# A change to a kernel

A Trainium2 kernel in raw Bass. Each change is traced through the code before it is run; then its result is given, and at the end why.

## The inputs

From the reference program:

~~~python
D_MODEL = 1024
BATCH = 1
SEQ = 1024
DEPTH = 2
DEC_BATCH = 8
DEC_SEQ = 4
PAST_LEN = 512
PAGE_SIZE = 128
N_MIXERS = 2
N_ATTN_LAYERS = (DEPTH + 1) // 2
N_CONV_LAYERS = DEPTH // 2
N_HEADS = 16
HEAD_DIM = D_MODEL // N_HEADS
N_KV_HEADS = 4
ROT_DIM = HEAD_DIM // 4
ROPE_THETA = 500000.0
IDX_HEADS = 8
IDX_DIM = 64
TOPK_MAX = 256
Q_BLOCK = 128
CONV_WIDTH = 3
D_FF = -(-8 * D_MODEL // (3 * 256)) * 256
EPS = 1e-6
Q_COLS = N_HEADS * HEAD_DIM
KV_COLS = N_KV_HEADS * HEAD_DIM
IQ_COLS = IDX_HEADS * IDX_DIM
ATTN_IN = Q_COLS + 2 * KV_COLS + IQ_COLS + IDX_DIM + IDX_HEADS
kernel_name = "dsa_shortconv_adaln_hybrid_step"
_drawn_inputs = setup_inputs
def setup_inputs(seed: int = 0) -> dict:
    key = jax.random.key(seed)
    ks = jax.random.split(key, 24)
    n_pages = PAST_LEN // PAGE_SIZE
    n_phys = (5 * DEC_BATCH * n_pages + 3) // 4
    def nrm(k, shape, scale=1.0):
        return scale * jax.random.normal(k, shape, jnp.float32)
    page_table = jax.random.permutation(ks[8], n_phys)[:DEC_BATCH * n_pages]
    page_table = page_table.reshape(DEC_BATCH, n_pages).astype(jnp.int32)
    return {
        "x_prompt": nrm(ks[0], (BATCH, SEQ, D_MODEL)),
        "x_sample": nrm(ks[1], (DEC_BATCH, DEC_SEQ, D_MODEL)),
        "c_prompt": nrm(ks[2], (BATCH, D_MODEL)),
        "c_sample": nrm(ks[3], (DEC_BATCH, D_MODEL)),
        "cache_k": nrm(ks[4], (N_ATTN_LAYERS, n_phys, PAGE_SIZE, N_KV_HEADS, HEAD_DIM)),
        "cache_v": nrm(ks[5], (N_ATTN_LAYERS, n_phys, PAGE_SIZE, N_KV_HEADS, HEAD_DIM)),
        "cache_kidx": nrm(ks[6], (N_ATTN_LAYERS, n_phys, PAGE_SIZE, IDX_DIM)),
        "state_conv": nrm(ks[7], (N_CONV_LAYERS, DEC_BATCH, CONV_WIDTH - 1, D_MODEL)),
        "page_table": page_table,
        "ada_w": nrm(ks[9], (DEPTH, D_MODEL, 6 * D_MODEL), 0.5 * D_MODEL ** -0.5),
        "ada_b": nrm(ks[10], (DEPTH, 6 * D_MODEL), 0.02),
        "norm1_g": 1.0 + nrm(ks[11], (DEPTH, D_MODEL), 0.02),
        "norm2_g": 1.0 + nrm(ks[12], (DEPTH, D_MODEL), 0.02),
        "final_g": 1.0 + nrm(ks[13], (D_MODEL,), 0.02),
        "attn_w_in": nrm(ks[14], (N_ATTN_LAYERS, D_MODEL, ATTN_IN), D_MODEL ** -0.5),
        "attn_w_out": nrm(ks[15], (N_ATTN_LAYERS, Q_COLS, D_MODEL), Q_COLS ** -0.5),
        "conv_w_in": nrm(ks[16], (N_CONV_LAYERS, D_MODEL, 3 * D_MODEL), D_MODEL ** -0.5),
        "conv_k": nrm(ks[17], (N_CONV_LAYERS, CONV_WIDTH, D_MODEL), CONV_WIDTH ** -0.5),
        "conv_w_out": nrm(ks[18], (N_CONV_LAYERS, D_MODEL, D_MODEL), D_MODEL ** -0.5),
        "ffn_w_gu": nrm(ks[19], (DEPTH, D_MODEL, 2 * D_FF), D_MODEL ** -0.5),
        "ffn_w_down": nrm(ks[20], (DEPTH, D_FF, D_MODEL), D_FF ** -0.5),
    }
def setup_inputs(seed=0):
    import zlib
    import numpy as np
    out = dict(_drawn_inputs(seed))
    spreads = {}
    factors = {'norm2_g': 6.551, 'final_g': 2.712, 'state_conv': 2.874}
    for name, (base, spread) in spreads.items():
        noise = np.random.default_rng([zlib.crc32(name.encode()), seed]).standard_normal(out[name].shape)
        drawn = base * np.exp(spread * noise) if base else spread * noise
        out[name] = __import__('jax').numpy.asarray(drawn.astype(out[name].dtype))
    for name, factor in factors.items():
        out[name] = (out[name] * factor).astype(out[name].dtype)
    return out
~~~

## The kernel

This version passes the check below. Parts that the changes do not touch are left out, as marked.

~~~python
from contextlib import ExitStack
import concourse.bass as bass
from concourse import mybir
F32 = mybir.dt.float32
F32R = mybir.dt.float32r
BF16 = mybir.dt.bfloat16
I32 = mybir.dt.int32
ACT = mybir.ActivationFunctionType
ALU = mybir.AluOpType
AX_X = mybir.AxisListType.X
P = 128
D = 1024
KT = D // P
SEQ = 1024
NB = 8
DS = 4
NS = NB * DS
T = SEQ + NS
NCH = 3
CH = T // NCH
# ... lines 21 to 34 left out
WR = 4
# ... lines 36 to 40 left out
SEG = {}
# ... lines 42 to 45 left out
UP0 = {}
_at = 0
for _name, _n in (("proj", N_PROJ), ("ffn0", N_FFN), ("conv", N_CONV), ("ffn1", N_FFN)):
    UP0[_name] = _at
    _at += _n
MM0 = {"proj": 0, "ffn0": 54, "conv": 54 + 6 * FT, "ffn1": 54 + 6 * FT + 9 * KT}
IT0 = {"out": 0, "ffn0": 3 * KT, "conv": 3 * KT + 3 * FT, "ffn1": 6 * KT + 3 * FT}
CK0 = {"out": 0, "ffn0": KT // 2, "conv": KT // 2 + FT // 2, "ffn1": KT + FT // 2}
def program(nc, x_prompt, x_sample, c_prompt, c_sample, cache_k, cache_v, cache_kidx, state_conv, page_table,
            ada_w, ada_b, norm1_g, norm2_g, final_g, attn_w_in, attn_w_out, conv_w_in, conv_k, conv_w_out,
            ffn_w_gu, ffn_w_down, k_ident, k_rot, k_cos, k_sin, k_causal, k_causal_s, k_bitf, k_biti,
            k_rep_i, k_sel_i, k_head, k_rep_a,
            y_prompt, y_sample, k_prompt, v_prompt, ki_prompt, conv_prompt, k_sample, v_sample, ki_sample,
            conv_sample):
    y_scr = nc.dram_tensor("y_scratch", [P, KT, T], F32, kind="Internal").ap()
    q_scr = nc.dram_tensor("q_scratch", [P, 12, T], F32, kind="Internal").ap()
    with ExitStack() as ctx:
        def sem(name):
            return ctx.enter_context(nc.semaphore(name))
        def sb(name, shape, dt=F32):
            return ctx.enter_context(nc.sbuf_tensor(name, shape, dt))
        def layout(*specs):
            with ExitStack() as inner:
                return [inner.enter_context(nc.sbuf_tensor(n, s, d)) for n, s, d in specs]
        ident = sb("ident", [P, P])
        rotm = sb("rotm", [P, P])
        ones = sb("ones", [P, P])
        vc = sb("vc", [P, 168])
        vec_b = vc[:, 0:96]
        vec_g = sb("vec_g", [P, 64])
        cT = vc[:, 96:168]
        uc = vc[:, 0:144].rearrange("p (k c) -> p k c", k=KT)
        sT = sb("sT", [P, KT, 2 * NB])
        mod = sb("mod", [P, 96, 9])
        gsc = sb("gsc", [P, 4, KT, 9])
        wraw = sb("wraw", [P, WR, KT, P])
        uhi = sb("uhi", [P, WR, KT, P], F32R)
        ulo = sb("ulo", [P, WR, KT, P], F32R)
        (y, hhi, hlo, draw, dhi, dlo, ahi, alo, sg, af, ssum, rstd, tsm, ub) = layout(
            ("y", [P, KT, T], F32), ("hhi", [P, KT, T], F32R), ("hlo", [P, KT, T], F32R),
# ... lines 86 to 93 stand in the diff
            ("psg", [P, 2, CH], F32), ("paf", [P, 2, CH], F32), ("pss", [P, CH], F32), ("prs", [P, CH], F32),
            ("qc_r", [P, 2, CH], F32), ("qst", [P, 3, CH], F32))
        (qiT, s_all, oT, Pb, PT, o_tok, cm, qcur, _3, _4, _5, _6, kiB, junk, qstage, s_smp, bv) = layout(
            ("qiT", [P, 4, T], F32), ("s_all", [P, 4224], F32), ("oT", [P, KT, T], F32), ("Pb", [P, 4, SEQ], F32),
            ("PT", [P, 2, SEQ], F32), ("o_tok", [P, D], F32), ("cm", [P, SEQ], F32), ("qcur", [P, 2, P], F32),
            ("_3", [P, 2, T], F32), ("_4", [P, T], F32), ("_5", [P, 9, 256], F32), ("_6", [P, 9, 8], F32),
            ("kiB", [P, T], F32), ("junk", [P, 4224 + LS], BF16), ("qstage", [P, KT, P], F32),
            ("s_smp", [P, LS], F32), ("bv", [P, 256], F32))
        (_7, relu, _8, Kr, Vr, xr, KTs, kxT, Ps, PTs, relS, qiS, qS, repa, repi, selis, vnew, qSr) = layout(
            ("_7", [P, KT, T], F32), ("relu", [P, 2, SEQ], F32), ("_8", [P, KT * T - 2 * SEQ], F32),
            ("Kr", [P, NPG, 256], F32), ("Vr", [P, NPG, 256], F32), ("xr", [P, NPG, 64], F32),
            ("KTs", [P, 2, LS], F32), ("kxT", [P, LS], F32), ("Ps", [P, LS], F32), ("PTs", [P, 5, P], F32),
            ("relS", [P, LS], F32), ("qiS", [64, NB, 8, DS], F32), ("qS", [P, KT, NS], F32),
            ("repa", [NS, P], F32), ("repi", [NS, 2, P], F32), ("selis", [P, 2, NS], F32), ("vnew", [DS, 256], F32),
            ("qSr", [P, 2, NB, 4 * DS], F32))
        pb = [ctx.enter_context(nc.psum_tensor(f"bank{i}", [P, 512], F32)) for i in range(0)]
        PS = ctx.enter_context(nc.psum_tensor("PS", [P, 8, 512], F32))
        bank = [PS[:, i, :] for i in range(8)]
        def wide(i):
            return PS[:, i:i + 2, :].rearrange("p b n -> p (b n)")
        vec_loaded, x_loaded, const_loaded = sem("vec_loaded"), sem("x_loaded"), sem("const_loaded")
        vec_mm, vec_rdy, c_rdy = sem("vec_mm"), sem("vec_rdy"), sem("c_rdy")
        xt_mm, x_evac = sem("xt_mm"), sem("x_evac")
        y_spilled, y_back = sem("y_spilled"), sem("y_back")
        w_loaded = [sem(f"w_loaded{i}") for i in range(WR)]
        wq_loaded = [sem(f"wq_loaded{i}") for i in range(WR)]
        d_loaded = [sem(f"d_loaded{i}") for i in range(2)]
        ada_mm, ada_read, gsc_rdy = sem("ada_mm"), sem("ada_read"), sem("gsc_rdy")
        up_hi, up_lo, up_mm = sem("up_hi"), sem("up_lo"), sem("up_mm")
        dn_hi, dn_lo, dn_mm, y_upd, y_tmp = sem("dn_hi"), sem("dn_lo"), sem("dn_mm"), sem("y_upd"), sem("y_tmp")
        silu_rdy, act_f, act_hi, act_lo = sem("silu_rdy"), sem("act_f"), sem("act_hi"), sem("act_lo")
        n_sq, n_add, n_stat, n_ms, n_rt, n_rs = (sem(f"n_{x}") for x in ("sq", "add", "stat", "ms", "rt", "rs"))
        n_t, n_sm, n_h, n_hi, n_lo = (sem(f"n_{x}") for x in ("t", "sm", "h", "hi", "lo"))
        rq_rdy, rot_mm, ts_rdy, qc_rdy, fin_rdy = (sem(x) for x in ("rq_rdy", "rot_mm", "ts_rdy", "qc_rdy", "fin_rdy"))
        q_stored = [sem(f"q_stored{i}") for i in range(3)]
        v_rdy, wi_row, tok_mm, tok_rdy, wi_rdy = (sem(x) for x in ("v_rdy", "wi_row", "tok_mm", "tok_rdy", "wi_rdy"))
        kv_stored = [sem(f"kv_stored{i}") for i in range(2)]
        vs_stored = sem("vs_stored")
        out_stored = sem("out_stored")
        x_part = [sem(f"x_part{i}") for i in range(5)]
        xa_evac, qi_loaded, kib_rdy = sem("xa_evac"), sem("qi_loaded"), sem("kib_rdy")
        ada_stg, ada_turn, mod_rdy = sem("ada_stg"), sem("ada_turn"), sem("mod_rdy")
        att_loaded, page_loaded = sem("att_loaded"), sem("page_loaded")
        qs_rdy, wir_mm, wir_rdy = sem("qs_rdy"), sem("wir_mm"), sem("wir_rdy")
        qsr_rdy = sem("qsr_rdy")
        kx_loaded, kx_mm, kx_rdy, sdot_mm, sdot_rdy, ssc_mm = (sem(x) for x in (
            "kx_loaded", "kx_mm", "kx_rdy", "sdot_mm", "sdot_rdy", "ssc_mm"))
        dot_mm, relu_rdy, score_rdy, sel = sem("dot_mm"), sem("relu_rdy"), sem("score_rdy"), sem("sel")
        mask_s_rdy, mask_rdy = sem("mask_s_rdy"), sem("mask_rdy")
        ks_loaded, vs_loaded, vn_loaded, rep_loaded, qs_loaded = (sem(x) for x in (
            "ks_loaded", "vs_loaded", "vn_loaded", "rep_loaded", "qs_loaded"))
        kst_mm, kst_rdy, ksn_rdy, ss_mm, ss_max, ss_neg, ss_exp, st_mm, st_ev, sv_mm, so_inv, so_rdy, sot_mm, sot_rdy = (
            sem(x) for x in ("kst_mm", "kst_rdy", "ksn_rdy", "ss_mm", "ss_max", "ss_neg", "ss_exp", "st_mm", "st_ev",
                             "sv_mm", "so_inv", "so_rdy", "sot_mm", "sot_rdy"))
        q_loaded, qcur_rdy, s_mm, p_max, p_neg, p_exp, tpa_mm, tpb_mm, eva, evb, pv_mm, r_inv, o_rdy = (
            sem(x) for x in ("q_loaded", "qcur_rdy", "s_mm", "p_max", "p_neg", "p_exp", "tpa_mm", "tpb_mm", "eva",
                             "evb", "pv_mm", "r_inv", "o_rdy"))
        ot_mm, ota, otb = sem("ot_mm"), sem("ota"), sem("otb")
        cv, cu_rdy, fin_mm, fin_ev, co_mm, co_ev = (sem(x) for x in ("cv", "cu_rdy", "fin_mm", "fin_ev", "co_mm", "co_ev"))
        fin_eva = sem("fin_eva")
        def after(eng, s, v):
            if not isinstance(v, int) or v > 0:
                eng.wait_ge(s, v)
        def chunk(n):
            return slice(CH * n, CH * (n + 1))
        def load_w(sp, seg, k, src, per=0, it=None, cols=P, free=None):
            n = SEG[seg] + k
            if free is not None:
                after(sp, *free)
            sp.dma_start(wraw[:, n % WR, :, 0:cols], src).then_inc(w_loaded[n % WR], 16)
        def raw_count(seg, k, per=0, it=None):
            n = SEG[seg] + k
            c = 16 * (n // WR + 1)
            return (n % WR, c if it is None else it * (4 * per) + c)
        def split_hi(act, seg, k, mm_free, per=0, it=None, cols=P):
            u = UP0[seg] + k
            slot, cnt = raw_count(seg, k, per, it)
            act.wait_ge(w_loaded[slot], cnt)
            if seg == "proj" and k < 8:
                act.wait_ge(wq_loaded[slot], 16 * (k // WR + 1))
            after(act, up_mm, mm_free)
            act.activation(uhi[:, u % WR, :, 0:cols], wraw[:, slot, :, 0:cols], ACT.Copy).then_inc(up_hi, 1)
        def split_lo(pool, seg, k, per=0, it=None, cols=P):
            u = UP0[seg] + k
            slot = (SEG[seg] + k) % WR
            after(pool, up_hi, u + 1 if it is None else it * per + u + 1)
            pool.tensor_tensor(ulo[:, u % WR, :, 0:cols], wraw[:, slot, :, 0:cols],
                               uhi[:, u % WR, :, 0:cols].bitcast(F32), ALU.subtract).then_inc(up_lo, 1)
        def product(pe, out, whi, wlo, xhi, xlo, count):
            n = 0
            for kt in range(count):
                for w, x in ((whi, xhi), (whi, xlo), (wlo, xhi)):
                    last = pe.matmul(out, w(kt), x(kt), start=(n == 0), stop=(n == 3 * count - 1))
                    n += 1
            return last
        def up_product(pe, out, slot, n, cols=P):
            return product(pe, out, lambda kt: uhi[:, slot, kt, 0:cols], lambda kt: ulo[:, slot, kt, 0:cols],
                           lambda kt: hhi[:, kt, chunk(n)], lambda kt: hlo[:, kt, chunk(n)], KT)
        def ada_src(m, it=None, per=0):
            return m
        def grp(g, i):
            return g if i is None else i * 2 + g
# ... lines 196 to 219 stand in the diff
            act.activation(mod[:, bass.ds(at, 4), :], bank[5][:, 0:36].rearrange("p (m c) -> p m c", m=4), ACT.Copy)\
                .then_inc(ada_read, 1)
        def dve_bias(dve, m0, m1, groups, count):
            dve.wait_ge(ada_read, groups)
            dve.tensor_tensor(mod[:, m0:m1, :], mod[:, m0:m1, :],
                              vec_b[:, m0:m1].unsqueeze(2).to_broadcast([P, m1 - m0, 9]), ALU.add).then_inc(mod_rdy, 1)
            dve.wait_ge(mod_rdy, count)
        def part(layer, which, ft=None):
            m = 48 * layer + 8 * which
            return mod[:, m:m + 8, :] if ft is None else mod[:, m + ft, :]
        NORM_SG = {0: (psg, paf, pss, prs)}
        def nbufs(q):
            return NORM_SG.get(q, (sg, af, ssum, rstd))
        def act_squares(act, q, n, ft, ready):
            b = nbufs(q)[0]
            k = (3 * q + n) * KT + ft
            ready(act, n, ft)
            after(act, n_add, k - 1)
            act.activation(b[:, k % 2, :], y[:, ft, chunk(n)], ACT.Square).then_inc(n_sq, 1)
        def dve_add(dve, q, n, ft):
            b, _, s, _ = nbufs(q)
            k = (3 * q + n) * KT + ft
            dve.wait_ge(n_sq, k + 1)
            if ft == 0:
                after(dve, n_stat, 3 * q + n)
                dve.tensor_copy(s[:], b[:, k % 2, :]).then_inc(n_add, 1)
            else:
                dve.wait_ge(n_add, k)
                dve.tensor_tensor(s[:], s[:], b[:, k % 2, :], ALU.add).then_inc(n_add, 1)
        def pe_stat(pe, q, n):
            pe.wait_ge(n_add, (3 * q + n + 1) * KT)
            after(pe, n_ms, 3 * q + n)
            pe.matmul(bank[4][:, 0:CH], ones[:], nbufs(q)[2][:], start=True, stop=True).then_inc(n_stat, 1)
        def dve_ms(dve, q, n):
            r = nbufs(q)[3]
            dve.wait_ge(n_stat, 3 * q + n + 1)
            after(dve, n_t, (3 * q + n) * KT)
            dve.tensor_scalar(r[:], bank[4][:, 0:CH], 1.0 / D, EPS, ALU.mult, ALU.add).then_inc(n_ms, 1)
        def act_root(act, q, n):
            r = nbufs(q)[3]
# ... lines 260 to 267 left out
        def dve_norm(dve, q, n, ft):
# ... lines 269 to 276 left out
            if n == 2 and q < 4:
# ... lines 278 to 281 left out
                g = gsc[:, q, ft, 1:9].unsqueeze(2).to_broadcast([P, NB, DS])
                sh = part(lay, pt, ft)[:, 1:9].unsqueeze(2).to_broadcast([P, NB, DS])
# ... lines 284 to 286 left out
        def act_norm(act, q, n, ft):
# ... lines 288 to 297 left out
            act.activation(hhi[:, ft, chunk(n)], a[:, k % 2, :], ACT.Copy).then_inc(n_hi, 1)
# ... lines 299 to 310 left out
        def act_split_d(act, c):
            for b in range(2):
                act.wait_ge(d_loaded[b], c * 16 + 16)
                after(act, dn_mm, c * 24)
                act.activation(dhi[:, b, :], draw[:, b, :], ACT.Copy).then_inc(dn_hi, 1)
# ... lines 316 to 320 left out
        def pe_down(pe, c, items, n, m0=0, m1=KT):
            for m in range(m0, m1):
# ... lines 323 to 328 left out
                product(pe, bank[6 + g % 2][:, 0:CH], lambda kt: dhi[:, kt, m * P:m * P + P],
                        lambda kt: dlo[:, kt, m * P:m * P + P], lambda kt: ahi[:, kt, chunk(n)],
                        lambda kt: alo[:, kt, chunk(n)], 2).then_inc(dn_mm, 1)
        def dve_down(dve, c, gate, n, m):
# ... lines 333 to 342 left out
            dve.tensor_tensor(tsm[:], b[:, PC:CH].rearrange("p (b t) -> p b t", t=DS),
                              gate(m)[:, 1:9].unsqueeze(2).to_broadcast([P, NB, DS]), ALU.mult).then_inc(y_tmp, 1)
            dve.wait_ge(y_tmp, c * 16 + (2 * m + 2))
            dve.tensor_tensor(y[:, m, SEQ:T], y[:, m, SEQ:T], tsm[:].rearrange("p b t -> p (b t)"), ALU.add)\
# ... lines 347 to 380 left out
            dve_ms(dve, q, 0)
            dve_recip(dve, q, 0)
            for m in range(KT):
                dve_down(dve, c, gate, 2, m)
                dve_add(dve, q, 1, m)
                dve_norm(dve, q, 0, m)
            dve_ms(dve, q, 1)
            dve_recip(dve, q, 1)
            for m in range(KT):
                dve_add(dve, q, 2, m)
                dve_norm(dve, q, 1, m)
            dve_ms(dve, q, 2)
            dve_recip(dve, q, 2)
            for m in range(KT):
                dve_norm(dve, q, 2, m)
        def act_final(act, n, ft):
            k = (12 + n) * KT + ft
            act.wait_ge(n_t, k + 1)
            act.activation(y[:, ft, chunk(n)], af[:, k % 2, :], ACT.Copy, scale=vec_g[:, 32 + ft:33 + ft])\
                .then_inc(n_h, 1)
        def sp_start(sp):
            sp.dma_start(ident[:], k_ident).then_inc(const_loaded, 16)
            sp.dma_start(vst[0:96, 0, :], ada_b.rearrange("l (m p) -> (l m) p", p=P)).then_inc(vec_loaded, 16)
            sp.dma_start(vst[0:16, 1, :], norm1_g.rearrange("l (m p) -> (l m) p", p=P)).then_inc(vec_loaded, 16)
            sp.dma_start(vst[16:32, 1, :], norm2_g.rearrange("l (m p) -> (l m) p", p=P)).then_inc(vec_loaded, 16)
            sp.dma_start(vst[32:40, 1, :], final_g.rearrange("(m p) -> m p", p=P)).then_inc(vec_loaded, 16)
            sp.dma_start(vst[40:64, 1, :], conv_k.rearrange("l j (m p) -> (l j m) p", p=P)).then_inc(vec_loaded, 16)
            sp.dma_start(vst[0:8, 2, :], c_prompt.rearrange("b (m p) -> (b m) p", p=P)).then_inc(vec_loaded, 16)
            sp.dma_start(vst[8:72, 2, :], c_sample.rearrange("b (m p) -> (b m) p", p=P)).then_inc(vec_loaded, 16)
            sp.dma_start(stst[0:2 * NB, :], state_conv.rearrange("l b c d -> (l b c) d")).then_inc(vec_loaded, 16)
            xp = x_prompt.rearrange("o (t p) d -> p (o t) d", p=P)
            for i in range(4):
                sp.dma_start(xst[:, 2 * i:2 * i + 2, :], xp[:, 2 * i:2 * i + 2, :]).then_inc(x_part[i], 16)
            sp.dma_start(xst[0:NS, 8, :], x_sample.rearrange("b t d -> (b t) d")).then_inc(x_part[4], 16)
            for k in range(ADA0):
                load_w(sp, "ada0", k, ada_block(k), free=(ada_mm, k - WR + 1))
            sp.dma_start(rotm[:], k_rot).then_inc(const_loaded, 16)
            sp.wait_ge(x_evac, 9)
            sp.wait_ge(xa_evac, 8)
            sp.dma_start(ropeC[:], k_cos).then_inc(const_loaded, 16)
# ... lines 421 to 427 stand in the diff
            pe.transpose(bank[0][:, 0:96], vst[0:96, 0, :], ident[0:96, 0:96])
            pe.transpose(bank[0][:, 96:160], vst[0:64, 1, :], ident[0:64, 0:64])
            pe.transpose(bank[6][:, 0:72], vst[0:72, 2, :], ident[0:72, 0:72]).then_inc(vec_mm, 1)
            for kt in range(KT):
                last = pe.transpose(bank[1][:, 16 * kt:16 * kt + 16], stst[0:2 * NB, kt * P:kt * P + P], ident[0:16, 0:16])
            last.then_inc(vec_mm, 1)
            for tt in range(9):
                w = P if tt < 8 else NS
                if tt == 8:
                    pe.wait_ge(x_part[4], 16)
                elif tt % 2 == 0:
                    pe.wait_ge(x_part[tt // 2], 16)
                after(pe, x_evac, tt - 1)
                after(pe, xa_evac, tt - 1)
                for kt in range(KT):
                    b = bank[2 + 2 * (tt % 2) + (kt // 4 if tt < 8 else 0)]
                    c = (kt % 4) * P if tt < 8 else kt * NS
                    last = pe.transpose(b[:, c:c + w], xst[0:w, tt, kt * P:kt * P + P], ident[0:w, 0:w])
                    if kt % 4 == 3:
                        last.then_inc(xt_mm, 1)
        def dve_start(dve):
            dve.memset(ones[:], 1.0)
            dve.wait_ge(vec_mm, 2)
            dve.tensor_copy(vec_b, bank[0][:, 0:96])
            dve.tensor_copy(vec_g[:], bank[0][:, 96:160])
            dve.tensor_copy(sT[:].rearrange("p k c -> p (k c)"), bank[1][:, 0:P]).then_inc(vec_rdy, 1)
            for tt in range(9):
                dve.wait_ge(xt_mm, 2 * tt + (1 if tt < 8 else 2))
                b = bank[2 + 2 * (tt % 2)]
                if tt < 8:
                    dve.tensor_copy(y[:, 0:4, tt * P:tt * P + P], b.rearrange("p (k t) -> p k t", k=4)).then_inc(x_evac, 1)
                else:
                    dve.tensor_copy(y[:, :, SEQ:T], b[:, 0:KT * NS].rearrange("p (k t) -> p k t", k=KT)).then_inc(x_evac, 1)
        def act_start(act):
            act.wait_ge(vec_mm, 1)
            act.activation(cT, bank[6][:, 0:72], ACT.Silu).then_inc(c_rdy, 1)
            for tt in range(8):
                act.wait_ge(xt_mm, 2 * tt + 2)
                act.activation(y[:, 4:8, tt * P:tt * P + P], bank[3 + 2 * (tt % 2)].rearrange("p (k t) -> p k t", k=4),
                               ACT.Copy).then_inc(xa_evac, 1)
        def x_there(eng, n, ft):
            if n == 0 and ft == 0:
                eng.wait_ge(x_evac, 9)
                eng.wait_ge(xa_evac, 8)
        def dve_gsc(dve, q):
            g0 = (0, 16, 8, 24)[q]
            lay, pt = sh_sc(q)
            dve.scalar_tensor_tensor(out=gsc[:, q], in0=part(lay, pt + 1), scalar=1.0,
                                     in1=vec_g[:, g0:g0 + 8].unsqueeze(2).to_broadcast([P, KT, 9]),
                                     op0=ALU.add, op1=ALU.mult).then_inc(gsc_rdy, 1)
        w_in = attn_w_in[0].rearrange("(c p) n -> p c n", p=P)
        def proj_src(t):
            if t < 8:
                return w_in[:, :, 0:D].rearrange("p c (a g r d) -> p c a g r d", a=2, g=2, r=4)[:, :, t // 4, :, t % 4, :]
            col = 1536 + (t - 8) * P if t < 12 else D + (t - 12) * P if t < 16 else 2048
            return w_in[:, :, col:col + (P if t < 16 else 72)]
        def sp_proj(sp):
            for t in range(N_PROJ):
                if t < WR:
                    load_wq(sp, t, (ada_mm, ADA0 - WR + t + 1))
                elif t < 8:
                    load_wq(sp, t, (up_lo, t - WR + 1))
                else:
                    if t >= WR + 4:
# ... lines 492 to 517 left out
        def load_wq(sp, t, free):
            n = SEG["proj"] + t
            after(sp, *free)
            sp.dma_start(wraw[:, n % WR, :, 0:64], proj_src(t)[:, :, 0, :]).then_inc(w_loaded[n % WR], 16)
            sp.dma_start(wraw[:, n % WR, :, 64:P], proj_src(t)[:, :, 1, :]).then_inc(wq_loaded[n % WR], 16)
# ... lines 523 to 532 left out
        def pe_proj(pe):
# ... lines 534 to 546 left out
            for tt in range(9):
# ... lines 548 to 550 left out
                tok = slice(tt * P, tt * P + w)
                product(pe, bank[m % 3][0:w, 0:256].rearrange("p (s n) -> p s n", s=2),
                        lambda kt: hhi[:, kt, tok], lambda kt: hlo[:, kt, tok],
                        lambda kt: uhi[:, 2:4, kt, :], lambda kt: ulo[:, 2:4, kt, :], KT).then_inc(up_mm, 1)
# ... lines 555 to 566 left out
            for tt in range(9):
# ... lines 568 to 572 left out
                for a in range(2):
                    pe.transpose(b[0:w, a * P:a * P + P], kT[:, a, tt * P:tt * P + w], ident[:])
                pe.transpose(b[0:w, 256:328], kw[0:72, tt * P:tt * P + w], ident[0:72, 0:72]).then_inc(tok_mm, 1)
        def act_proj(act):
            for t in range(4):
                split_hi(act, "proj", t, 0)
            for t in list(range(14)) + [16]:
                rows = P if t < 14 else 72
                for n in range(NCH):
# ... lines 582 to 587 left out
                    act.activation(psg[0:rows, r % 2, :], bank[m % 3][0:rows, 0:CH], ACT.Copy).then_inc(rq_rdy, 1)
# ... lines 589 to 608 left out
            rows = P if t < 14 else 64
            dve.wait_ge(rot_mm, r + 1)
            after(dve, fin_rdy, r - 1)
            dve.tensor_tensor(paf[0:rows, r % 2, :], bank[5 + r % 2][0:rows, 0:CH], ropeS[0:rows, chunk(n)], ALU.mult)\
                .then_inc(ts_rdy, 1)
            dve.wait_ge(qc_rdy, r + 1)
            dve.wait_ge(ts_rdy, r + 1)
            if t < 12:
                after(dve, q_stored[n], 16 * t)
                out = qst[:, n, :]
            else:
                out = kT[:, t - 12, chunk(n)] if t < 14 else kw[0:64, chunk(n)]
            dve.tensor_tensor(out, qc_r[0:rows, r % 2, :], paf[0:rows, r % 2, :], ALU.add).then_inc(fin_rdy, 1)
            if t == 14:
                dve.tensor_copy(kw[64:72, chunk(n)], psg[64:72, r % 2, :]).then_inc(wi_row, 1)
        def pool_proj(pool):
            for t in range(4):
                split_lo(pool, "proj", t)
            for t in range(15):
                rows = P if t < 14 else 64
                for n in range(NCH):
                    r = 3 * t + n
                    pool.wait_ge(rq_rdy, r + 1)
                    after(pool, fin_rdy, r - 1)
                    pool.tensor_tensor(qc_r[0:rows, r % 2, :], psg[0:rows, r % 2, :], ropeC[0:rows, chunk(n)], ALU.mult)\
                        .then_inc(qc_rdy, 1)
                if t + WR < N_PROJ:
                    split_lo(pool, "proj", t + WR, cols=P if t + WR < 16 else 72)
        def pe_norm0(pe):
            pe.wait_ge(c_rdy, 1)
            pe_stat(pe, 0, 0)
            for g in range(ADA0 // 4):
                pe_ada(pe, "ada0", g)
                if g:
                    pe_ada_turn(pe, g - 1, start_stage)
            pe_ada_turn(pe, ADA0 // 4 - 1, start_stage)
            pe_stat(pe, 0, 1)
            pe_stat(pe, 0, 2)
        def act_norm0(act):
            for ft in range(KT):
                act_squares(act, 0, 0, ft, x_there)
            act_root(act, 0, 0)
            act.wait_ge(vec_mm, 2)
            for g in range(ADA0 // 4):
                act_ada_stage(act, g, start_stage)
                if g:
                    act_ada_take(act, g - 1)
            act_ada_take(act, ADA0 // 4 - 1)
            act.wait_ge(gsc_rdy, 1)
            for n in range(2):
                for ft in range(KT):
                    act_squares(act, 0, n + 1, ft, x_there)
                    act_norm(act, 0, n, ft)
                act_root(act, 0, n + 1)
            for ft in range(KT):
                act_norm(act, 0, 2, ft)
        def dve_norm0(dve):
            for ft in range(KT):
                dve_add(dve, 0, 0, ft)
            dve_ms(dve, 0, 0)
            dve_recip(dve, 0, 0)
            dve.wait_ge(vec_rdy, 1)
            dve_bias(dve, 0, ADA0, ADA0 // 4, 1)
            dve_gsc(dve, 0)
            dve.wait_ge(gsc_rdy, 1)
            for n in range(NCH):
                for ft in range(KT):
                    if n < 2:
                        dve_add(dve, 0, n + 1, ft)
                    dve_norm(dve, 0, n, ft)
                if n < 2:
                    dve_ms(dve, 0, n + 1)
                    dve_recip(dve, 0, n + 1)
        def pool_norm_all(pool, q):
            for n in range(NCH):
                for ft in range(KT):
                    pool_norm(pool, q, n, ft)
        G0, G1 = ADA0 // 4, (ADA0 + ADA1) // 4
        def sp_ada1(sp):
            for k in range(WR):
                load_w(sp, "ada1", k, ada_block(ADA0 + k), free=(up_lo, N_PROJ - WR + k + 1))
            for k0, m0, cnt in ((WR, ADA0 + WR, 28), (WR + 28, 48, 48)):
                w = ada_w[m0 // 48].rearrange("(c p) n -> p c n", p=P)
                with sp.Fori(0, cnt // 4) as i:
                    for b in range(4):
                        sp.wait_ge(ada_mm, i * 4 + (ADA0 + k0 - WR + b + 1))
                        sp.dma_start(wraw[:, (SEG["ada1"] + k0 + b) % WR],
# ... lines 696 to 702 stand in the diff
                    pe_ada(pe, "ada1", g + 1, i)
                    pe_ada_turn(pe, g, stage, i)
            pe_ada(pe, "ada1", G1 - 1)
            pe_ada_turn(pe, G1 - 2, stage)
# ... lines 707 to 713 stand in the diff
                    act_ada_stage(act, g + 1, stage, i)
                    act_ada_take(act, g, i)
            act_ada_stage(act, G1 - 1, stage)
            act_ada_take(act, G1 - 2)
            act_ada_take(act, G1 - 1)
        def dve_gains(dve):
            dve_bias(dve, ADA0, ADA0 + ADA1, G1, 2)
            for q in range(1, 4):
                dve_gsc(dve, q)
            dve.wait_ge(gsc_rdy, 4)
        TILES = list(range(2, 8))
        L_OF = {i: P * (i + 1) for i in range(8)}
        S_AT = {}
        at = 0
        for i in TILES:
            S_AT[i] = at
            at += L_OF[i]
        def causal(i):
            return cm[:, SEQ - P - P * i:SEQ - P - P * i + L_OF[i]]
        def score(i):
            return s_all[:, S_AT[i]:S_AT[i] + L_OF[i]]
        bvi = bv[:].bitcast(I32)
        MX, NG, SM, RI = 0, 4, 8, 12
        BITF, BITI, WIR, HM, BS = 32, 64, 100, 104, 192
        def sp_att(sp):
            sp.wait_ge(fin_rdy, 45)
            sp.wait_ge(tok_rdy, 9)
            for b in range(2):
                sp.wait_ge(kv_stored[b], 32 * (5 - b))
            sp.wait_ge(up_mm, 54)
            sp.dma_start(bv[:, BITF:BITF + 32], k_bitf).then_inc(att_loaded, 16)
            sp.dma_start(bvi[:, BITI:BITI + 33], k_biti).then_inc(att_loaded, 16)
            sp.dma_start(bv[:, HM:HM + 8], k_head).then_inc(att_loaded, 16)
            sp.dma_start(bvi[0:1, 152:184], page_table.rearrange("(o b) n -> o (b n)", o=1)).then_inc(page_loaded, 16)
            sp.dma_start(cm[:], k_causal).then_inc(att_loaded, 16)
            sp.dma_start(repi[:], k_rep_i).then_inc(att_loaded, 16)
            sp.dma_start(selis[:], k_sel_i).then_inc(att_loaded, 16)
            sp.dma_start(s_smp[0:NS, :], k_causal_s).then_inc(att_loaded, 16)
            sp.dma_start(qS[:], q_scr[:, 0:8, SEQ:T]).then_inc(qs_loaded, 16)
            sp.wait_ge(page_loaded, 16)
            for b in range(NB):
# ... lines 755 to 761 left out
            for b in range(NB):
# ... lines 763 to 775 left out
            for i in range(8):
                if i:
                    sp.wait_ge(qcur_rdy, 8 * i)
                else:
                    sp.wait_ge(ada_turn, G1)
                sp.dma_start(qstage[:], q_scr[:, 0:8, P * i:P * i + P]).then_inc(q_loaded, 16)
        def pe_index_s(pe):
# ... lines 783 to 788 left out
            for b in range(NB):
# ... lines 790 to 792 left out
                for n in range(NPG):
                    last = pe.transpose(bank[4][0:64, n * P:n * P + P], xr[:, n, :], ident[:])
# ... lines 795 to 802 left out
                if j == 3:
                    pe.wait_ge(sdot_rdy, g + 1)
                    for c in (slice(0, PAST), slice(PAST, LS)):
                        last = pe.matmul(wide(2)[0:NS, c], selis[:, g, :], relS[:, c], start=(g == 0), stop=(g == 1))
                    last.then_inc(ssc_mm, 1)
        def dve_index_s(dve):
# ... lines 809 to 812 left out
            q = qiT[:, :, SEQ:T].rearrange("p j (b t) -> p j b t", t=DS)
# ... lines 814 to 821 left out
            for b in range(NB):
# ... lines 823 to 835 left out
        def cols(L):
            return [slice(c, min(c + 512, L)) for c in range(0, L, 512)]
# ... lines 838 to 876 left out
        def dve_select(dve, entries, first):
# ... lines 878 to 880 left out
            cnt, ge, kk, sig, th, cand, inc = range(7)
# ... lines 882 to 884 left out
            def count(j, threshold):
                s, rows, L, _ = entries[j]
                at = threshold if isinstance(threshold, float) else one(cand, j)[0:rows]
                return dve.tensor_scalar(junk[0:rows, offs[j]:offs[j] + L], s, at, 0.0, ALU.is_ge, ALU.add,
                                         accum_out=one(cnt, j)[0:rows])
# ... lines 890 to 893 left out
            for j, (s, rows, L, k) in enumerate(entries):
                ins = dve.tensor_scalar(one(ge, j), one(cnt, j), float(k), None, ALU.is_ge)
# ... lines 896 to 910 left out
            def small(step, g, i):
                a, b = groups[g]
                if step == 1:
                    signal(dve.tensor_tensor(v(ge, a, b), v(cnt, a, b), v(kk, a, b), ALU.is_ge))
# ... lines 915 to 948 left out
            for j, (s, rows, L, k) in reversed(list(enumerate(entries))):
                c = slice(0, L)
                A, B = relu[0:rows, 0, c], relu[0:rows, 1, c]
                t = one(cand, j)[0:rows]
                n = one(cnt, j)[0:rows]
# ... lines 954 to 963 left out
        def pe_att_s(pe):
            pe.wait_ge(mask_rdy, 1)
            pe.wait_ge(qsr_rdy, 1)
            for b in range(NB):
                pe.wait_ge(ks_loaded, 80 * (b + 1))
                after(pe, kst_rdy, 2 * b)
                for a in range(2):
                    for n in range(NPG):
                        last = pe.transpose(bank[4 + a][:, n * P:n * P + P], Kr[:, n, a * P:a * P + P], ident[:])
                last.then_inc(kst_mm, 1)
                pe.wait_ge(kst_rdy, 2 * b + 2)
                for c in (slice(0, PAST), slice(PAST, LS)):
# ... lines 976 to 983 left out
                for n in range(NPG):
                    pe.transpose(bank[2][:, n * P:n * P + P], Ps[:, n * P:n * P + P], ident[:])
                pe.transpose(bank[3][0:DS, 0:P], Ps[:, PAST:LS], ident[:]).then_inc(st_mm, 1)
# ... lines 987 to 996 left out
                pe.transpose(bank[7][0:64, 0:P], Ps[:, 0:64], ident[:]).then_inc(sot_mm, 1)
                pe.wait_ge(sot_rdy, 2 * b + 2)
        def dve_att_s(dve):
# ... lines 1000 to 1004 left out
            for b in range(NB):
# ... lines 1006 to 1028 left out
        def act_att_s(act):
            for b in range(NB):
# ... lines 1031 to 1052 left out
        def pe_turn(pe, i, hh, r):
# ... lines 1054 to 1058 left out
            for j in range(i + 1):
                last = pe.transpose(bank[4 + j // 4][:, (j % 4) * P:(j % 4) * P + P], Pb[:, hh, j * P:j * P + P], ident[:])
# ... lines 1061 to 1076 left out
        def pe_att(pe):
            for i in range(8):
# ... lines 1079 to 1093 left out
                for ft in range(KT):
                    last = pe.transpose(bank[4 + ft // 4][:, (ft % 4) * P:(ft % 4) * P + P],
                                        o_tok[:, ft * P:ft * P + P], ident[:])
# ... lines 1097 to 1117 left out
        def dve_out(dve, i, hh, r):
# ... lines 1119 to 1126 left out
            o = o_tok[:, 0:D].rearrange("p (x r d) -> p x r d", x=4, r=4)[:, hh]
# ... lines 1128 to 1156 left out
        def act_turned(act, i, hh, r):
# ... lines 1158 to 1161 left out
            act.activation(PT[:, hh % 2, 0:w], bank[4][:, 0:w], ACT.Copy).then_inc(eva, 1)
        def act_att(act):
            for i in range(8):
# ... lines 1165 to 1174 left out
                act.activation(oT[:, 0:4, P * i:P * i + P], bank[4].rearrange("p (k t) -> p k t", k=4), ACT.Copy)\
                    .then_inc(ota, 1)
        def pool_att(pool):
            for i in range(8):
                pool.wait_ge(q_loaded, 16 * (i + 1))
                for a in range(2):
                    after(pool, s_mm, 16 * i - 2 + 2 * a)
                    pool.tensor_copy(qcur[:, a, :], qstage[:, 4 * a, :]).then_inc(qcur_rdy, 1)
                with pool.Fori(1, 4) as r:
                    for a in range(2):
                        pool.wait_ge(s_mm, r * 4 + (16 * i - 2 + 2 * a))
                        pool.tensor_copy(qcur[:, a, :], qstage[:, bass.ds(r + 4 * a, 1), :].rearrange("p o t -> p (o t)"))\
# ... lines 1187 to 1193 left out
        def sp_out(sp):
            for k in range(WR):
                load_w(sp, "ffn0", k, gu_src(0, k), free=(ada_mm, 96 - WR + k + 1))
# ... lines 1197 to 1210 left out
        def act_out(act):
# ... lines 1212 to 1214 left out
            for lc in range(4):
                act_split_d(act, lc)
                after(act, dn_mm, 24 * lc)
                for jj in range(2):
                    for n in range(NCH):
                        act.activation(ahi[:, jj, chunk(n)], oT[:, 2 * lc + jj, chunk(n)], ACT.Copy).then_inc(act_hi, 1)
# ... lines 1221 to 1246 left out
        def sp_ffn(sp, name, layer):
# ... lines 1248 to 1250 left out
            with sp.Fori(0, FT // 2 - 1) as i:
                for k in range(4):
                    n = SEG[name] + 4 + k
                    sp.wait_ge(up_lo, i * 4 + (u0 + k + 1))
                    sp.dma_start(wraw[:, n % WR], gu_src(layer, 4 + k, i)).then_inc(w_loaded[n % WR], 16)
# ... lines 1256 to 1289 left out
        def act_ffn_item(act, name, jj, n, lc=0, i=None):
# ... lines 1291 to 1297 left out
            act.activation(ahi[:, jj, chunk(n)], af[:, p, :], ACT.Copy).then_inc(act_hi, 1)
# ... lines 1299 to 1362 left out
        def conv_src(k):
            ft, b = divmod(k, 3)
            col = (1, 2, 0)[b] * D + ft * P
# ... lines 1366 to 1401 left out
        def act_conv(act):
            for ft in range(KT):
                for n in range(NCH):
# ... lines 1405 to 1409 left out
                    act.activation(sg[:, p, :], bank[2 * p][:, 0:CH], ACT.Copy).then_inc(silu_rdy, 1)
                    act.wait_ge(act_f, f + 1)
                    act.activation(ahi[:, ft % 2, chunk(n)], af[:, p, :], ACT.Copy).then_inc(act_hi, 1)
# ... lines 1413 to 1486 left out
        def pe_end(pe):
            pe.wait_ge(n_add, 15 * KT)
            pe_stat(pe, 4, 2)
            for tt in range(9):
# ... lines 1491 to 1494 left out
                for kt in range(KT):
                    b = bank[2 * (tt % 2) + kt // 4]
                    last = pe.transpose(b[0:w, (kt % 4) * P:(kt % 4) * P + P], y[:, kt, tt * P:tt * P + w], ident[:])
                    if kt % 4 == 3:
# ... lines 1499 to 1501 left out
            for kt in range(KT):
                last = pe.transpose(bank[2 + kt // 4][0:18, (kt % 4) * P:(kt % 4) * P + P], uc[:, kt, :], ident[:])
            last.then_inc(co_mm, 1)
        def dve_end(dve):
            for tt in range(9):
                w = P if tt < 8 else NS
                dve.wait_ge(fin_mm, 2 * tt + 1)
                dve.tensor_copy(xst[0:w, tt, 0:512], bank[2 * (tt % 2)][0:w, :]).then_inc(fin_ev, 1)
            dve.wait_ge(co_mm, 1)
            dve.tensor_copy(stst[0:18, 0:512], bank[2][0:18, :]).then_inc(co_ev, 1)
            dve.tensor_copy(stst[0:18, 512:D], bank[3][0:18, :]).then_inc(co_ev, 1)
        def act_end(act):
            for tt in range(9):
                w = P if tt < 8 else NS
                act.wait_ge(fin_mm, 2 * tt + 2)
                act.activation(xst[0:w, tt, 512:D], bank[2 * (tt % 2) + 1][0:w, :], ACT.Copy).then_inc(fin_eva, 1)
        def sp_end(sp):
            yp = y_prompt.rearrange("o (t p) d -> p (o t) d", p=P)
            for tt in range(9):
# ... lines 1521 to 1523 left out
                sp.dma_start(dst, xst[0:P if tt < 8 else NS, tt, :]).then_inc(out_stored, 16)
            sp.wait_ge(co_ev, 2)
            sp.dma_start(conv_prompt.rearrange("l b c d -> (l b c) d"), stst[0:2, :]).then_inc(out_stored, 16)
            sp.dma_start(conv_sample.rearrange("l b c d -> (l b c) d"), stst[2:18, :]).then_inc(out_stored, 16)
# ... lines 1528 to 1602 left out
def _constants():
    import numpy as np
    pos = np.concatenate([np.arange(SEQ), np.tile(PAST + np.arange(DS), NB)]).astype(np.float32)
    inv = (np.float32(500000.0) ** (-np.arange(0, 16, 2, dtype=np.float32) / np.float32(16))).astype(np.float32)
    ang = (pos[:, None] * inv[None, :]).astype(np.float32)
    cos, sin = np.cos(ang).T, np.sin(ang).T
    C, S, R = np.ones((P, T), np.float32), np.zeros((P, T), np.float32), np.zeros((P, P), np.float32)
# ... lines 1610 to 1619 left out
    row = np.arange(P)
# ... lines 1621 to 1626 left out
    rep_a = np.zeros((NS, NB, P), np.float32)
    for b in range(NB):
# ... lines 1629 to 1637 left out
_OUTS = [(1, SEQ, D), (NB, DS, D), (1, 1, SEQ, 4, 64), (1, 1, SEQ, 4, 64), (1, 1, SEQ, 64), (1, 1, 2, D),
         (1, NB, DS, 4, 64), (1, NB, DS, 4, 64), (1, NB, DS, 64), (1, NB, 2, D)]
# ... lines 1640 to 1656 left out
~~~

## The check

Each version is built for the chip and then run in the instruction-level simulator with its race detector on. The run must end, and the outputs must be finite and agree with the reference within bounds. A version can fail by a data race, a semaphore race, a deadlock, NaN or inf, wrong values, a read of memory that it has not written, or a refusal by the build. The simulator fills memory that was never written with NaN and refuses most reads of bytes that still belong to an earlier tile.

## Change 1, to the kernel above

~~~diff
--- before.py
+++ after.py
@@ -86,8 +86,8 @@
             ("draw", [P, 2, D], F32), ("dhi", [P, 2, D], F32R), ("dlo", [P, 2, D], F32R),
             ("ahi", [P, 2, T], F32R), ("alo", [P, 2, T], F32R), ("sg", [P, 2, CH], F32), ("af", [P, 2, CH], F32),
             ("ssum", [P, CH], F32), ("rstd", [P, CH], F32), ("tsm", [P, NB, DS], F32), ("ub", [P, 2 + SEQ + NB * 6], F32))
-        (_0, xst, vst, stst) = layout(("_0", [P, KT, T], F32), ("xst", [P, 9, D], F32), ("vst", [P, 3, P], F32),
-                                  ("stst", [2 * NB + 2, D], F32))
+        (_0, xst, vst, stst, stg) = layout(("_0", [P, KT, T], F32), ("xst", [P, 9, D], F32), ("vst", [P, 3, P], F32),
+                                  ("stst", [2 * NB + 2, D], F32), ("stg", [P, 2, P], F32))
         (_1, _2, kT, kw, v_tok, wi_tok, ropeC, ropeS, psg, paf, pss, prs, qc_r, qst) = layout(
             ("_1", [P, KT, T], F32), ("_2", [P, 2 * KT, T], F32), ("kT", [P, 2, T], F32), ("kw", [P, T], F32),
             ("v_tok", [P, 9, 256], F32), ("wi_tok", [P, 9, 8], F32), ("ropeC", [P, T], F32), ("ropeS", [P, T], F32),
@@ -196,24 +196,29 @@
         def pe_ada(pe, seg, g, i=None):
             k = 4 * g if seg == "ada0" else 4 * g - ADA0
             after(pe, ada_stg, grp(g - 1, i))
-            for b in range(4):
-                slot, cnt = raw_count(seg, k + b, 8, i)
-                pe.wait_ge(w_loaded[slot], cnt)
-                for kt in range(KT):
-                    last = pe.matmul(bank[6 + g % 2][0:9, P * b:P * b + P], cT[:, kt:72:KT], wraw[:, slot, kt, :],
+            for kt in range(KT):
+                for b in range(4):
+                    slot, cnt = raw_count(seg, k + b, 8, i)
+                    if kt == 0:
+                        pe.wait_ge(w_loaded[slot], cnt)
+                    last = pe.matmul(bank[6 + g % 2][32 * b:32 * b + 9, 0:P], cT[:, kt:72:KT], wraw[:, slot, kt, :],
                                      start=(kt == 0), stop=(kt == KT - 1))
-                last.then_inc(ada_mm, 1)
+                    if kt == KT - 1:
+                        last.then_inc(ada_mm, 1)
         def pe_ada_turn(pe, g, stage, i=None):
             pe.wait_ge(ada_stg, grp(g + 1, i))
             after(pe, ada_read, grp(g, i))
             for b in range(4):
-                last = pe.matmul(bank[5][:, 9 * b:9 * b + 9], stage[0:9, g % 2, P * b:P * b + P], ident[0:9, 0:9],
-                                 start=True, stop=True)
+                q = slice(32 * b, 32 * b + 9)
+                last = pe.matmul(bank[5][:, 9 * b:9 * b + 9], stage[q, g % 2, :], ident[q, q], start=True, stop=True)
             last.then_inc(ada_turn, 1)
         def act_ada_stage(act, g, stage, i=None):
             act.wait_ge(ada_mm, 4 * g + 4 if i is None else i * 8 + (4 * g + 4))
             after(act, ada_turn, grp(g - 1, i))
-            act.activation(stage[0:9, g % 2, :], bank[6 + g % 2][0:9, :], ACT.Copy).then_inc(ada_stg, 1)
+            for b in range(4):
+                q = slice(32 * b, 32 * b + 9)
+                last = act.activation(stage[q, g % 2, :], bank[6 + g % 2][q, 0:P], ACT.Copy)
+            last.then_inc(ada_stg, 1)
         def act_ada_take(act, g, i=None):
             act.wait_ge(ada_turn, grp(g + 1, i))
             at = 4 * g if i is None else i * 8 + 4 * g
@@ -421,7 +426,7 @@
             sp.dma_start(ropeS[:], k_sin).then_inc(const_loaded, 16)
         def ada_block(m):
             return ada_w[m // 48].rearrange("(c p) n -> p c n", p=P)[:, :, (m % 48) * P:(m % 48 + 1) * P]
-        start_stage = stst[:].rearrange("p (a x) -> p a x", a=2)
+        start_stage = stg[:]
         def pe_start(pe):
             pe.wait_ge(vec_loaded, 128)
             pe.wait_ge(const_loaded, 16)
@@ -696,7 +701,7 @@
                                      w[:, :, bass.ds(i * (4 * P) + ((m0 % 48) + b) * P, P)])\
                             .then_inc(w_loaded[(SEG["ada1"] + k0 + b) % WR], 16)
         def pe_ada1(pe):
-            stage = qstage[:].rearrange("p (a x) t -> p a (x t)", a=2)
+            stage = qstage[:, 0:2, :]
             pe_ada(pe, "ada1", G0)
             with pe.Fori(0, (G1 - G0) // 2 - 1) as i:
                 for g in (G0, G0 + 1):
@@ -707,7 +712,7 @@
             pe_ada_turn(pe, G1 - 1, stage)
             pe.wait_ge(ada_read, G1)
         def act_ada1(act):
-            stage = qstage[:].rearrange("p (a x) t -> p a (x t)", a=2)
+            stage = qstage[:, 0:2, :]
             act_ada_stage(act, G0, stage)
             with act.Fori(0, (G1 - G0) // 2 - 1) as i:
                 for g in (G0, G0 + 1):
~~~

### Trace

1. The hunks, in order.
- Layout: adds `stg` `[P, 2, P]` F32 after `stst` in the second overlay.
- `pe_ada`: kt becomes the outer loop. Block b now writes `bank[6 + g % 2][32*b:32*b+9, 0:P]`, and each slot is waited for only at kt 0.
- `pe_ada_turn`: block b reads `stage[q, g % 2, :]` and `ident[q, q]`, q = 32b..32b+8. The output is still `bank[5][:, 9*b:9*b+9]`.
- `act_ada_stage`: four copies, one per q, with one `ada_stg` increment on the last.
- `start_stage` becomes `stg[:]`.
- `pe_ada1` and `act_ada1`: the stage becomes `qstage[:, 0:2, :]`.

2. Place of `stg`, from the overlay base. `_0` is 8·1056·4 = 33792 bytes, `xst` ends at 70656, `vst` at 72192, `stst` at 76288 and `stg` at 77312. The first overlay holds `y` to 33792, `hhi` to 67584 and `hlo` to 101376, so the total does not grow.
Could `hlo` be written over a live `stg`? The overlap is `hlo` elements 2176 to 2431, which is ft 2, columns 64 to 319, chunk 0. In `act_norm0` every `act_ada_take` comes before `act_norm`, and the last take waits for the last `ada_turn`. The printed `hhi` write with `.then_inc(n_hi, 1)` follows on that ACT queue. The low split subtracts that `hhi`; its lines are left out, but the normalization it feeds on also needs `gsc_rdy`, which depends on every `ada_read`. The `stg` reads end first.

3. `qstage` region. Its offset is 137280, and the new stage ends at 138304. The third overlay has `paf` at 134816 to 137632 and `pss` to 139040, so the stage covers a `paf` tail and a `pss` head. The old stage covered 137280 to 141376 on partitions 0 to 8.
Does the wider partition range, up to 104, meet a new accessor? The `paf` writes use `paf[0:rows, ...]` with rows of 128 or 64 in `dve_rope` and all partitions in the first normalization, and the `pss` writes cover all partitions. Each such operation already included partitions 0 to 8, so no instruction newly shares these bytes; columns shrink. At the far end, `sp.wait_ge(ada_turn, G1)` precedes the first load into `qstage`. No new overlap is found.

4. `pe_ada` counts. For g = 0, slots 0 to 3 are awaited at kt 0 as b runs 0 to 3. At kt 7 the four matmuls add one each, so `ada_mm` = 4. For g = 1, load 4 waits for `ada_mm` ≥ 1, load 7 for ≥ 4; all come from group 0. In the loop, `i * 8 + (4 * g + 4)` still matches two groups of four.
Could slot 0 be refilled while another kt reads it? Its increment is on kt 7, its last read, and the Trainium skill's TensorE page says matmuls start and complete in program order. The ring cannot stall, since after the first group of each segment the loads depend only on the group before.

5. Four open accumulation groups in one bank. The order is kt 0 for b 0 to 3 with `start`, then kt 1, through kt 7. Would b = 1's start clear the bits of b = 0? The outputs start at partitions 0, 32, 64 and 96, nine rows each. The Trainium skill's PSUM page gives the zero region as bank × written quadrants and says groups in different quadrants are independent. Different column tiles may share a bank at once on disjoint partitions. All four use K = 128 from partition 0, so they share the row position. This part holds.

6. Reuse of banks 6 and 7. Group g waits for `ada_stg` ≥ g − 1, so group g − 2 has been staged before its bank is written again. Bank 6 first held the `vst` transpose; `pe_norm0` waits for `c_rdy`, incremented by its reader.

7. `act_ada_stage`. The four copies keep the same partitions on both sides, with 128 columns each. Is one increment on the last enough for the first three? ScalarE's queue is strict FIFO, and the increment is on an engine instruction, so it follows the last copy. `after(act, ada_turn, grp(g - 1, i))` protects `stage[..., g % 2, :]` from group g − 2. Every row read by the turn is written here first, under the same name. `ident` is fully loaded, and the diagonal block at 32b is an identity.

8. `pe_ada_turn`, with b by hand. For b = 0, stationary `stage[0:9]` and moving `ident[0:9, 0:9]`, output all 128 partitions of bank 5, columns 0 to 8. For b = 1 the operands start at partition 32, output columns 9 to 17. For b = 2 they start at 64, and for b = 3 at 96, columns 27 to 35. K is 9, so each matmul fits in one 32-row tile, and the four row tiles differ.
Before the change all four started at partition 0. Now rows 0, 32, 64 and 96 are addressed in sequence, with nothing between the matmuls and only `last.then_inc(ada_turn, 1)` at the end.

9. Question: does TensorE's program order keep those four writes apart in bank 5? The skill's PSUM page says different row tiles cannot access the same PSUM bank at the same time, and that software must synchronize them. It reports two such writes raising `PSUM_COLLISION` at four or more fp32 columns; here there are nine. The TensorE page has matmuls in distinct row groups starting about 4 ns apart, so in-order completion does not stop overlap. All outputs cover all four quadrants, so disjoint columns do not help.
The wait for `ada_read` at the head of the turn covers only the reader of the previous group. No wait closes b = 1 against b = 0.

10. Repetition and values. The same sequence occurs for every group, in `pe_norm0` and in `pe_ada1`. Apart from the collision, block b gives `stage[q].T @ I`, the same [128, 9] result in the same columns, so `act_ada_take` would read the right layout.

11. Weighing. Space, semaphore counts, column-tile accumulation and staging all hold. The one open fault is in the turn: four matmuls from different row tiles write bank 5 with nothing between them, first met at group 0. Whether the simulator's detector enforces this between two TensorE instructions is not shown, which leaves a real chance of passing. The forecast is a PSUM bank conflict in `pe_ada_turn`.

Verdict before the run: it fails with a data race (chance of passing: 42 in 100).

### Result

The version failed with a data race.

~~~text
PsumBankConflict: PSUM bank conflict (core 0): PE WRITE(PS) and the earlier PE WRITE(PS) both use PSUM bank 5, partitions 0-31, and nothing orders them: the earlier instruction is PE instruction #149 and engine PE is only synchronized with PE instructions through #116. PSUM collision: two Tensor Engine matmuls from different row tiles (stationary operands at SBUF partitions 0 and 32, tiling mode 32x128) write the same PSUM bank quadrant (partitions 0-127 and 0-127) without ordering. The PE array runs different row tiles of one tiling mode concurrently; on trn2 this is NRT error 1004 (PSUM_COLLISION) at 4 or more fp32 columns per matmul and silently wrong sums at 1-2 columns.
Prior Instruction I-1822 :  PE Matmult wait:S[ada_stg]>=1 out=[dt.float32@PS_set+2560:[[4096, 128], [1, 9]]] in=[dt.float32@ident_set:[[128, 9], [1, 9]], dt.float32@stg_set:[[256, 9], [1, 128]]] start_tensor_calc=True stop_tensor_calc=True tile_size=(32, 128) tile_position=(0, 0) 
Current Instruction I-1823 :  PE Matmult out=[dt.float32@PS_set+2569:[[4096, 128], [1, 9]]] in=[dt.float32@ident_set+4128:[[128, 9], [1, 9]], dt.float32@stg_set+8192:[[256, 9], [1, 128]]] start_tensor_calc=True stop_tensor_calc=True tile_size=(32, 128) tile_position=(32, 0) 
Prior Instruction Traceback:
  File
~~~

## Trying a fix

Steps 8 and 9 found this fault: instructions I-1822 and I-1823 are blocks b = 0 and b = 1 of `pe_ada_turn`, row tiles 0 and 32, in bank 5. A repair must make each block wait for the preceding matmul's completion; one private semaphore leaves `ada_turn` counts alone.

~~~diff
--- before.py
+++ after.py
@@ -134,4 +134,5 @@
         xa_evac, qi_loaded, kib_rdy = sem("xa_evac"), sem("qi_loaded"), sem("kib_rdy")
         ada_stg, ada_turn, mod_rdy = sem("ada_stg"), sem("ada_turn"), sem("mod_rdy")
+        ada_blk = sem("ada_blk")
         att_loaded, page_loaded = sem("att_loaded"), sem("page_loaded")
         qs_rdy, wir_mm, wir_rdy = sem("qs_rdy"), sem("wir_mm"), sem("wir_rdy")
@@ -211,5 +212,9 @@
             for b in range(4):
                 q = slice(32 * b, 32 * b + 9)
+                if b:
+                    pe.wait_ge(ada_blk, 3 * g + b if i is None else i * 6 + (3 * g + b))
                 last = pe.matmul(bank[5][:, 9 * b:9 * b + 9], stage[q, g % 2, :], ident[q, q], start=True, stop=True)
+                if b < 3:
+                    last.then_inc(ada_blk, 1)
             last.then_inc(ada_turn, 1)
         def act_ada_stage(act, g, stage, i=None):
~~~

Each turn adds three to `ada_blk`, so block b waits for 3g + b; two turns per loop pass give i * 6. The next turn's block 0 is already behind `ada_read`, whose reader waited for block 3. A miscount would deadlock, but groups 0 to G1 - 1 occur once each. The extra semaphore, the loop's wait expressions and a fault hidden in the column-tiled `pe_ada` are the remaining risks, all smaller than the evidence for passing. Chance of passing: 87 in 100.

The patched version passed the check.

The patched version passed, which confirms that waits on `ada_blk` order the four writes; it was not run on a chip. The patch cures the fault and keeps the four 32-partition blocks. It gives up the overlap of the four row tiles within a turn. The words "A repair must make each block wait" are too strict: the rule would also be met by outputs in different banks, or by operands that all start at one 32-partition row position. "A miscount would deadlock" holds only for a count set too high: one set too low would leave a pair of writes unordered.

## Why change 1 failed

The deciding rule is in the Trainium skill's PSUM page: different row tiles of one tiling mode may not write one bank quadrant at the same time, and software must order them. Before the change the turn read `stage[0:9, ...]` and `ident[0:9, 0:9]`, all from partition 0, hence one row tile.

A chip would be harmed too: the page measured error 1004 at four or more fp32 columns.

The trace in hindsight. Step 9 decided it, on the lines set out in step 8. Group 0, named in step 11 as the first to meet the fault, agrees with the message's `wait:S[ada_stg]>=1`. The overlay sums recount correctly: `stg` at 76288, `qstage` at 137280, and `hlo` elements 2176 to 2431 in ft 2. The result settles step 11's doubt whether two TensorE writes are checked against each other: they are. Step 2 rested partly on left-out lines of the low split, and says so. The failing run stopped at bank 5. The patched version keeps the overlay, the staging, the column tiles and the later `qstage` use of steps 2 to 7, and its pass agrees with what those steps found by argument.

To carry over. When matmuls that write one PSUM bank have their operands moved to different 32-partition starts, check whether they have become different row tiles of one tiling mode with overlapping output quadrants, since TensorE's in-order completion does not order those writes.
